# Transformer layer with delta-rule mixer, spatial gating and sixteen routed experts

A Trainium2 kernel in Tile, and a series of changes to it. Each change is traced through the code, then its result is given.

The kernel places nearly all on-chip data by hand: `reg(kb, ...)` puts a buffer at a kilobyte offset inside one slab, and many buffers reuse the same bytes at different times. Weights and activations are split into a high and a low part, and most of the large products are built from three matmuls per step, accumulated in one PSUM tile. After the mixer, a list of short steps interleaves the output projection, the first layer norm, the router logits and the ranking of tokens per expert. Each expert then works on up to 128 token rows in one of five `XG` buffers, and a conditional block handles tokens whose rank reaches `CAP`. Dependencies on bytes are tracked and turned into semaphores by the framework, while `K` keeps chosen instructions in code order on their engine.

## The inputs

The reference program's inputs, by name, type and shape:

~~~text
x: float32 [1, 512, 1024]
w_in: float32 [1, 1024, 8208]
conv_w: float32 [1, 4, 3072]
a_log: float32 [1, 8]
dt_bias: float32 [1, 8]
dn_norm_g: float32 [1, 128]
w_dn_out: float32 [1, 1024, 1024]
sgu_ln_g: float32 [1, 1024]
sgu_ln_b: float32 [1, 1024]
spatial_w: float32 [1, 8, 128, 128]
spatial_b: float32 [1, 8, 128]
w_sgu_out: float32 [1, 1024, 1024]
w_out: float32 [1, 1024, 1024]
ln1_g: float32 [1, 1024]
ln1_b: float32 [1, 1024]
router_group_w: float32 [1, 1024, 4]
router_group_b: float32 [1, 4]
router_expert_w: float32 [1, 1024, 16]
router_expert_b: float32 [1, 16]
expert_w_gate: float32 [1, 16, 1024, 256]
expert_w_up: float32 [1, 16, 1024, 256]
expert_w_down: float32 [1, 16, 256, 1024]
ln2_g: float32 [1, 1024]
ln2_b: float32 [1, 1024]
~~~

## The kernel

This version passes the check below. Parts that the changes do not touch are left out, as marked.

~~~python
import math
from collections import deque
from contextlib import ExitStack
import numpy as np
import concourse.bass as bass
import concourse.tile as tile
from concourse import mybir
from concourse._compat import with_exitstack
F32 = mybir.dt.float32
F32R = mybir.dt.float32r
F16 = mybir.dt.float16
BF16 = mybir.dt.bfloat16
I32 = mybir.dt.int32
AF = mybir.ActivationFunctionType
ALU = mybir.AluOpType
AX = mybir.AxisListType
D = 1024
S = 512
NT = 4
H = 8
KT = 8
NE = 16
FF = 256
ALPHA = 2.0 ** 0.25
LN_EPS = 1e-5
NORM_EPS = 1e-6
NEG = -1e30
CAP = 128
NBLK = S // CAP
COLS = {"q": 0, "k": 1024, "v": 2048, "z": 3072, "ab": 4096, "u": 4112, "vs": 5136, "gdn": 6160, "gsgu": 7184}
@with_exitstack
def body(ctx: ExitStack, tc: tile.TileContext, P: dict, out):
    nc = tc.nc
    V, A, G, T, SP = nc.vector, nc.scalar, nc.gpsimd, nc.tensor, nc.sync
    psA = ctx.enter_context(tc.tile_pool(name="psA", bufs=4, space=bass.MemoryType.PSUM))
    psB = ctx.enter_context(tc.tile_pool(name="psB", bufs=4, space=bass.MemoryType.PSUM))
    dram = ctx.enter_context(tc.tile_pool(name="dram", bufs=1, space=bass.MemoryType.DRAM))
    AKB = 196
    CKB = 11.75
    n_all = int((AKB + CKB) * 256)
    first = nc.sbuf_base
    slab = nc.alloc_sbuf_tensor("slab", [128, n_all], F32)
    base = -(-first // 32) * 32
    uid = [0]
    def place(off, n, dt, parts=128):
        uid[0] += 1
        return nc.alloc_sbuf_tensor_at(f"r{uid[0]}", [parts, n], dt, offset=base + off * 4).ap()
    def shaped(ap, shape):
        names = "abcd"[:len(shape)]
        if len(shape) == 1:
            return ap
        return ap.rearrange(f"p ({' '.join(names)}) -> p {' '.join(names)}", **{n: v for n, v in zip(names[1:], shape[1:])})
    def reg(kb, *shape, dt=F32):
        n = int(np.prod(shape))
        o = int(round(kb * 256))
        assert o + n <= n_all, (kb, shape)
        return shaped(place(o, n, dt), shape)
    def regr(kb, *shape):
        return reg(kb, *shape, dt=F32R)
    def both(kb, *shape):
        return reg(kb, *shape), regr(kb, *shape)
    f_ = lambda ap: ap.bitcast(F32)
    def pa():
        t = psA.tile([128, 512], F32, name="pa")
        return t
    def pb():
        t = psB.tile([128, 512], F32, name="pb")
        return t
    def v3(ap, b=128):
        return ap.rearrange("p (a b) -> p a b", b=b)
    coff = [AKB * 256]
    def carve(off, shape, dt, parts=128):
        half = dt in (F16, BF16)
        n = int(np.prod(shape))
        w = (n + 1) // 2 if half else n
        assert off + w <= n_all, (off, shape)
        return shaped(place(off, n, dt, parts), shape), off + -(-w // 8) * 8
    def cst(*shape, dt=F32, parts=128):
        ap, coff[0] = carve(coff[0], shape, dt, parts)
        return ap
    def temps(kb, limit_kb):
        o = [int(kb * 256)]
        def get(*shape, dt=F32, parts=128):
            ap, o[0] = carve(o[0], shape, dt, parts)
            assert o[0] <= limit_kb * 256, (kb, o)
            return ap
        return get
# ... lines 88 to 92 left out
    def bcast(src_ap, n):
        return bass.AP(tensor=src_ap.tensor, offset=src_ap.offset, ap=[[0, 128], [1, n]])
    def brow(al, src_ap, n):
        t = al(n)
        SP.dma_start(t, bcast(src_ap, n))
        return t
    XR = reg(104, NT, D)
    XHI = regr(0, KT, S)
    XLO = regr(16, KT, S)
    x_in = P["x"][0].rearrange("(i p) d -> p i d", p=128)
    def xload(n):
        SP.dma_start(XR[:, :, n * 256:n * 256 + 256], x_in[:, :, n * 256:n * 256 + 256])
    xload(0)
    w_in = P["w_in"][0]
    K = tc.keep_in_program_order
    WRAW = [32, 40, 48]
    WHI = [56, 64]
    wcnt = [0]
    def split(raw, lo, hi, eng=V, pin=lambda ins: ins):
        pin(A.activation(hi, raw, AF.Copy))
        pin(eng.tensor_tensor(lo, raw, f_(hi), ALU.subtract))
# ... lines 114 to 128 left out
        def __init__(self, aps):
            self.aps, self.kn = aps, aps[0].shape[1]
        def __getitem__(self, ix):
            p, k, c = ix
            return self.aps[k // self.kn][p, k % self.kn, c]
    def wload(src, fetched=None, pin=lambda ins: ins):
        parts, i = fetched or wfetch(src)
        kn, n = parts[0][0].shape[1:]
        his = [regr(WHI[i % 2] + m * 8 / len(parts), kn, n) for m in range(len(parts))]
        for (raw, lo), hi in zip(parts, his):
            split(raw, lo, hi, V, pin)
        return Pieces(his), Pieces([lo for _, lo in parts])
    def wcol(name, cch):
        return w_in[:, COLS[name] + cch * 256:COLS[name] + (cch + 1) * 256]
    def whalf(src, cg, kh):
        return src[kh * 512:kh * 512 + 512, cg * 512:cg * 512 + 512]
# ... lines 145 to 166 left out
    V.memset(ones, 1.0)
    def warm(n):
        p = pb()
        for _ in range(n):
            K(T.matmul(p[:, 0:128], ones, ones, start=True, stop=True))
    def xturn(k):
        p = pb()
        for i in range(NT):
            K(T.transpose(p[:, i * 128:(i + 1) * 128], XR[:, i, k * 128:(k + 1) * 128], ident))
        K(A.activation(XHI[:, k, :], p, AF.Copy))
        K(V.tensor_tensor(XLO[:, k, :], p, f_(XHI[:, k, :]), ALU.subtract))
    def mm3(o, lh, ll, rh, rl, first, last, pin=lambda ins: ins):
        pin(T.matmul(o, lh, rh, start=first, stop=False))
        pin(T.matmul(o, lh, rl, start=False, stop=False))
        pin(T.matmul(o, ll, rh, start=False, stop=last))
    def chan_tile(w, j, rh=None, rl=None, pin=lambda ins: ins):
        whi, wlo = w
        p = pa()
        for k in range(KT):
            mm3(p, whi[:, k, j * 128:(j + 1) * 128], wlo[:, k, j * 128:(j + 1) * 128],
                XHI[:, k, :] if rh is None else rh(k), XLO[:, k, :] if rl is None else rl(k),
                k == 0, k == KT - 1, pin)
        return p
    def tok_half(p, w, i, kh, lh=None, ll=None, cs=slice(0, 512), pin=lambda ins: ins, ks=range(4)):
        whi, wlo = w
        ts = slice(i * 128, (i + 1) * 128)
        for k in ks:
            mm3(p, (XHI if lh is None else lh)[:, kh * 4 + k, ts], (XLO if ll is None else ll)[:, kh * 4 + k, ts],
                whi[:, k, cs], wlo[:, k, cs], kh + k == 0, kh == 1 and k == 3, pin)
    def tok_group(src, cg, use):
        ps = []
        for kh in range(2):
            w = wload(whalf(src, cg, kh))
            for i in range(NT):
                if kh == 0:
                    ps.append(pa())
                tok_half(ps[i], w, i, kh)
                if kh == 1:
                    use(i, ps[i])
    Z = reg(168, NT, D)
    def z_use(cg, pin=lambda ins: ins):
        return lambda i, p: pin(A.activation(Z[:, i, cg * 512:(cg + 1) * 512], p, AF.Silu))
    warm(8)
    pz = [pa() for _ in range(NT)]
    def z_first(w, kh, m):
        for i in range(NT):
            tok_half(pz[i], w, i, kh, pin=K, ks=range(2 * m, 2 * m + 2))
# ... lines 214 to 228 left out
    HC = (H, NT)
# ... lines 230 to 288 left out
    gcd = dram.tile([32, 128], F32, name="gcd")
    SP.dma_start(gcd, gcT)
    QK = reg(136, NT, H, 128)
    DM = QK
    KTr = reg(72, H, S)
    QTr = reg(88, H, S)
    VT = reg(104, NT, H, 128)
    AT = reg(120, NT, H, 128)
    XM = reg(152, NT, H, 128)
    YM = AT
    CONV = [192, 194]
    ccnt = [0]
    def scratch(*shape):
        ccnt[0] += 1
        return reg(CONV[ccnt[0] % 2], *shape)
    def conv_silu(p, n, dst):
        acc = scratch(S)
        wc = lambda j: colT[:, j * 24 + n:j * 24 + n + 1]
        A.activation(acc, p, AF.Copy, scale=wc(3))
        for s in (1, 2, 3):
            V.scalar_tensor_tensor(acc[:, s:], p[:, :S - s], wc(3 - s), acc[:, s:], op0=ALU.mult, op1=ALU.add)
        return A.activation(dst, acc, AF.Silu)
# ... lines 311 to 316 left out
    def a_matrix(h):
        p = pkk[h]
        for c in range(NT):
            V.scalar_tensor_tensor(AT[:, c, h], p[:, c * 128:(c + 1) * 128], fk[:, h, c:c + 1], DM[:, c, h],
                                   op0=ALU.mult, op1=ALU.mult)
# ... lines 322 to 351 left out
    PRD = reg(160, 256)
    XD = reg(184, 32, 32)
    XDT = reg(188, 32, 32)
    dA = dram.tile([4, 32, 32, 32], F32, name="dA")
    dX = dram.tile([4, 32, 32, 32], F32, name="dX")
    dY = dram.tile([4, 32, 32, 32], F32, name="dY")
# ... lines 358 to 425 left out
    def block_level(n, c, hs):
        qm, ym = XM[:, c, hs, 0:n], YM[:, c, hs, 128 - n:128]
        p = pb()
        for u in range(4):
            T.matmul(p[:n, u * n:(u + 1) * n], qm[:, u], ym[:, u], start=True, stop=True)
        pv = v3(p[:n, 0:4 * n], n)
        if n == 96:
            V.tensor_tensor(ym[:n], ym[:n], pv, ALU.subtract)
        elif hs.start:
            A.activation(ym[:n], pv, AF.Copy, scale=-1.0)
        else:
            V.tensor_scalar(ym[:n], pv, -1.0, None, op0=ALU.mult)
# ... lines 438 to 462 left out
    SS = reg(184, H, 128)
    QS = reg(188, H, 128)
    KD = reg(192, H, 128)
    B128 = lambda ap: ap[:, :, None].to_broadcast([128, 4, 128])
    for c in range(NT):
# ... lines 468 to 475 left out
        for hh in range(2):
            hs = slice(hh * 4, hh * 4 + 4)
            if c > 0:
# ... lines 479 to 488 left out
                for u in range(4):
                    h = hh * 4 + u
                    A.activation(QS[:, h], p[:, u * 128:(u + 1) * 128], AF.Copy, scale=Gc[:, h, c:c + 1])
            p = pb()
            for u in range(4):
# ... lines 494 to 511 left out
            else:
                A.activation(QK[:, c, hs], v3(p), AF.Copy)
    UG = [both(152 + 2 * gi, S) for gi in range(8)]
    for cch in range(4):
# ... lines 516 to 519 left out
    def rsqrt(y, t, a):
        n = t.shape[1]
        yi, ti = y.bitcast(I32), t.bitcast(I32)
        V.tensor_scalar(yi, ti, 1, None, op0=ALU.logical_shift_right)
        V.tensor_tensor(yi, magic.to_broadcast([128, n]), yi, ALU.subtract)
        for _ in range(3):
            V.tensor_tensor(a, y, y, ALU.mult)
            V.scalar_tensor_tensor(a, a, -0.5, t, op0=ALU.mult, op1=ALU.mult)
            V.scalar_tensor_tensor(y, a, 1.5, y, op0=ALU.add, op1=ALU.mult)
    OHI = regr(72, NT, H, 128)
    OLO = regr(88, NT, H, 128)
    ms, ory, ort = cst(NT, H), cst(NT, H), cst(NT, H)
    early.append(coff[0])
    for c in range(NT):
        for h in range(H):
# ... lines 535 to 540 left out
        for hh in range(2):
            hs = slice(hh * 4, hh * 4 + 4)
            p = pb()
            for u in range(4):
                T.transpose(p[:, u * 128:(u + 1) * 128], QK[:, c, hh * 4 + u], ident)
            A.activation(OHI[:, c, hs], v3(p), AF.Copy, scale=ngc_)
            V.scalar_tensor_tensor(OLO[:, c, hs], v3(p), ngc_, f_(OHI[:, c, hs]), op0=ALU.mult, op1=ALU.subtract)
    VS = reg(104, NT, D)
    for cg in range(2):
        tok_group(w_in[:, COLS["vs"]:COLS["vs"] + D], cg,
                  lambda i, p: A.activation(VS[:, i, cg * 512:(cg + 1) * 512], p, AF.Gelu))
    WSR = reg(120, 8, 128)
    WST = reg(124, 8, 128)
    EG = reg(128, 8, 128)
# ... lines 555 to 557 left out
    for hh in range(2):
        p = pb()
        for u in range(4):
            T.transpose(p[:, u * 128:(u + 1) * 128], WSR[:, hh * 4 + u], ident)
        A.activation(WST[:, hh * 4:hh * 4 + 4], v3(p), AF.Copy)
    SP.dma_start(EG.rearrange("p a b -> p (a b)"), bcast(P["spatial_b"][0], 1024))
    for hh in range(2):
# ... lines 565 to 572 left out
    def ln_part(ap, i, n, parts):
        w = D // parts
        V.bn_stats(st[:, i, n], ap[:, n * w:(n + 1) * w])
    def rstd_steps(c):
        yi = rst.bitcast(I32)
        V.tensor_scalar(yi[:, c], lnt.bitcast(I32)[:, c], 1, None, op0=ALU.logical_shift_right)
        V.tensor_tensor(yi[:, c], magic, yi[:, c], ALU.subtract)
        V.tensor_scalar(lnt[:, c], lnt[:, c], -0.5, None, op0=ALU.mult)
        for _ in range(3):
            V.tensor_scalar(lna[:, c], rst[:, c], rst[:, c], lnt[:, c], op0=ALU.mult, op1=ALU.mult)
            V.tensor_scalar(rst[:, c], lna[:, c], 1.5, rst[:, c], op0=ALU.add, op1=ALU.mult)
    def ln_stats(i, parts):
        V.bn_aggr(mv[:, i], st[:, i, 0:parts])
        c = slice(i, i + 1)
        V.tensor_scalar(lnt[:, c], mv[:, i, 1:2], LN_EPS, None, op0=ALU.add)
        rstd_steps(c)
        V.scalar_tensor_tensor(nmr[:, c], mv[:, i, 0:1], -1.0, rst[:, c], op0=ALU.mult, op1=ALU.mult)
# ... lines 590 to 594 left out
    GHI = regr(136, 8, S)
    SG = [reg(188, 4, 128), reg(190, 4, 128)]
    SIG = [reg(184, S), reg(186, S)]
    w1 = wload(wcol("gdn", 0))
    first_gates, done = [], []
    for j in range(2):
        first_gates.append(chan_tile(w1, j, pin=lambda ins: done.append(ins) or ins))
        A.activation(SIG[j], first_gates[j], AF.Sigmoid)
    for gi in range(8):
        p = pb()
        with tc.issue_after(done[23].ins):
            for i in range(NT):
                T.matmul(p[:, i * 128:(i + 1) * 128], VS[:, i, gi * 128:(gi + 1) * 128], WST[:, gi], start=True,
# ... lines 608 to 612 left out
        G.tensor_tensor(u_, u_, s_.rearrange("p a b -> p (a b)"), ALU.mult)
        A.activation(GHI[:, gi], u_, AF.Copy)
        V.tensor_tensor(gl_, u_, f_(GHI[:, gi]), ALU.subtract)
    YHI = regr(104, 8, S)
    YLO = regr(168, 8, S)
    YT = [reg(188, S), reg(190, S)]
    HT = reg(120, NT, D)
    for i in range(NT):
        SP.dma_start(HT[:, i, :], x_in[:, i, :])
    for cch in range(4):
        cols = slice(cch * 256, (cch + 1) * 256)
# ... lines 624 to 637 left out
        for j in range(2):
# ... lines 639 to 641 left out
            G.tensor_tensor(YT[j], YT[j], SIG[j], ALU.add)
            A.activation(YHI[:, n], YT[j], AF.Copy)
            V.tensor_tensor(YLO[:, n], YT[j], f_(YHI[:, n]), ALU.subtract)
    GR_RAW = [0, 8, 16, 24, 72, 80, 88, 96, 136, 144, 152, 160, 104, 112, 64, 176]
    GR_HI = [56, 32, 40, 48]
    order = []
    for e in range(NE + 1):
        if e < NE:
            order += [(e, 0), (e, 1)]
        if e > 0:
            order.append((e - 1, 2))
    raws, ready = {}, {}
    free, at, nload, last_load = deque(GR_RAW), {}, [0], [None]
    def eload():
        n = nload[0]
        if n >= len(order):
            return
        nload[0] += 1
        e, part = order[n]
        kb = at[n] = free.popleft()
        if part < 2:
            raw, lo = both(kb, 4, 512)
            ks = slice(part * 512, part * 512 + 512)
            SP.dma_start(raw[:, :, 0:FF], P["expert_w_gate"][0][e][ks].rearrange("(k p) f -> p k f", p=128))
            SP.dma_start(raw[:, :, FF:512], P["expert_w_up"][0][e][ks].rearrange("(k p) f -> p k f", p=128))
        else:
            raw, lo = both(kb, 2, D)
            last_load[0] = SP.dma_start(raw, P["expert_w_down"][0][e].rearrange("(k p) d -> p k d", p=128))
        raws[order[n]] = raw, lo
    def esplit(n, later=False):
        if n >= len(order):
            return
        e, part = order[n]
        raw, lo = raws[order[n]]
        kb = GR_HI[n % len(GR_HI)]
        hi = regr(kb, 4, 512) if part < 2 else regr(kb, 2, D)
        ready[order[n]] = hi, lo
        halves = (slice(0, 2), slice(2, 4)) if part < 2 else (slice(0, 1), slice(1, 2))
        for s in halves:
            K(A.activation(hi[:, s], raw[:, s], AF.Copy))
        def rest():
            for s in halves:
                K(V.tensor_tensor(lo[:, s], raw[:, s], f_(hi[:, s]), ALU.subtract))
        if later:
            return rest
        rest()
    LNR = reg(184, 2, D)
    def ln_rows(gname, bname, dst):
        SP.dma_start(dst[:, 0], bcast(P[gname][0], D))
        SP.dma_start(dst[:, 1], bcast(P[bname][0], D))
# ... lines 692 to 694 left out
    SP.dma_start(wr[:, :, 4:20], P["router_expert_w"][0].rearrange("(k p) n -> p k n", p=128))
    late = temps(early[0] / 256, early[1] / 256)
    rb = late(20)
    SP.dma_start(rb[:, 0:4], bcast(P["router_group_b"][0], 4))
# ... lines 699 to 712 left out
    def out_half(cg, i, kh, cs=slice(0, 512)):
        if kh == 0:
            po[cg, i] = pa()
        p = po[cg, i][:, 0:cs.stop - cs.start]
        tok_half(p, wq[cg, kh], i, kh, YHI, YLO, cs, *([K] if cg else []))
        if kh == 1:
            hc = HT[:, i, cg * 512 + cs.start:cg * 512 + cs.stop]
            V.scalar_tensor_tensor(hc, hc, ALPHA, p, op0=ALU.mult, op1=ALU.add)
            V.bn_stats(st[:, i, cg + (cs.start > 0)], hc)
    for cg in range(2):
        for kh in range(2):
            wq[cg, kh] = wload(whalf(wo, cg, kh))
            if cg == 0:
                for i in range(NT):
                    out_half(0, i, kh)
    for n in range(12):
        eload()
    hD = dram.tile([S, D], F32, name="hD")
    lg = late(NT, 20)
    lgT = late(128, parts=20)
    lgb = late(20)
    rt = temps(48, 54)
    jp2 = rt(128, dt=I32)
    G.iota(jp2, pattern=[[1, 128]], base=0, channel_multiplier=-1)
    upper_s = late(128, dt=BF16)
    V.tensor_scalar(upper_s, jp2, 0.0, None, op0=ALU.is_gt)
    ones_b = late(128, dt=BF16)
    V.memset(ones_b, 1.0)
    iof, irb, pid = late(16), late(128, dt=BF16), late(1)
    G.iota(iof, pattern=[[1, 16]], base=0, channel_multiplier=0, allow_small_or_imprecise_dtypes=True)
    G.iota(irb, pattern=[[1, 128]], base=0, channel_multiplier=0, allow_small_or_imprecise_dtypes=True)
    G.iota(pid, pattern=[[0, 1]], base=0, channel_multiplier=1, allow_small_or_imprecise_dtypes=True)
    below, places = late(4, 4), late(2, 4)
    G.iota(below, pattern=[[1, 4], [-1, 4]], base=0, channel_multiplier=0, allow_small_or_imprecise_dtypes=True)
    V.tensor_scalar(below, below, 0.0, None, op0=ALU.is_gt)
    G.iota(places, pattern=[[1, 2], [1, 4]], base=-3, channel_multiplier=0, allow_small_or_imprecise_dtypes=True)
    eps1 = late(1)
    G.memset(eps1, LN_EPS)
    lns = late(NT)
    A.activation(lns[:, 0:1], eps1, AF.Sqrt)
    PT = [reg(192 + n, 2, 128) for n in range(4)]
    RO = reg(54, NT, 2, 128, dt=BF16)
    EO, EA, rk2 = cst(NT, 2, 16), cst(NT, 16, dt=BF16), cst(NT, 2)
    TE = late(NT, 2, 2, 16, dt=BF16)
    cmp, ra, rb_, oh2, s16 = rt(5, 4, 4), rt(5, 4), rt(5, 4), rt(2, 5, 4), rt(16)
    def normalize(i, w):
        a, b = HT[:, i, 0:w], HT[:, i, w:D]
        A.activation(b, b, AF.Identity, scale=rst[:, i:i + 1], bias=nmr[:, i:i + 1])
        G.tensor_tensor(b, b, LNR[:, 0, w:D], ALU.mult)
        G.tensor_tensor(b, b, LNR[:, 1, w:D], ALU.add)
        V.scalar_tensor_tensor(a, a, rst[:, i:i + 1], LNR[:, 1, 0:w], op0=ALU.mult, op1=ALU.add)
    ptc, plg, ptl = [0], [], {}
    def transposes(i, cch):
        p = pb()
        for u in range(2):
            k = cch * 2 + u
            K(T.transpose(p[:, u * 128:(u + 1) * 128], HT[:, i, k * 128:(k + 1) * 128], ident))
        ptl[i, cch] = PT[ptc[0] % 4]
        ptc[0] += 1
        A.activation(ptl[i, cch], v3(p[:, 0:256]), AF.Copy)
    def logits_part(i, cch):
        if not plg:
            plg.append(pa())
        lp = plg[0][32 * i:32 * i + 20, 0:128]
        for u in range(2):
            k = cch * 2 + u
            K(T.matmul(lp, wrg[:, k, :], ptl[i, cch][:, u], start=k == 0, stop=k == KT - 1))
        if cch == 3:
            A.activation(lgT, lp, AF.Copy)
    def rank_one_hot(ro, rk, i):
        for n in range(2):
            V.tensor_scalar(ro[:, i, n], irb, rk[:, i, n:n + 1], None, op0=ALU.is_equal)
    def finish(i):
        w = 384 if i < NT - 1 else D
        plt[i] = pb()
# ... lines 788 to 791 left out
        V.tensor_scalar(lnt[:, c], mv[:, i, 1:2], -0.5, -0.5 * LN_EPS, op0=ALU.mult, op1=ALU.add)
        a, b = HT[:, i, 0:w], HT[:, i, w:D]
        V.scalar_tensor_tensor(a, a, mv[:, i, 0:1], LNR[:, 0, 0:w], op0=ALU.subtract, op1=ALU.mult)
        V.reciprocal(rst[:, c], lns[:, c])
        V.tensor_scalar(lna[:, c], rst[:, c], rst[:, c], lnt[:, c], op0=ALU.mult, op1=ALU.mult)
# ... lines 797 to 802 left out
        V.scalar_tensor_tensor(a, a, rst[:, i:i + 1], LNR[:, 1, 0:w], op0=ALU.mult, op1=ALU.add)
        stored[i] = SP.dma_start(hD[i * 128:(i + 1) * 128], HT[:, i])
    def choose(i):
        V.scalar_tensor_tensor(lgb, gsb[:, 0], nmr[:, i:i + 1], gsb[:, 1], op0=ALU.mult, op1=ALU.add)
        V.scalar_tensor_tensor(lg[:, i], plt[i][:, :20], rst[:, i:i + 1], lgb, op0=ALU.mult, op1=ALU.add)
# ... lines 808 to 811 left out
        V.tensor_tensor(cmp, cmp, below[:, None].to_broadcast(full), ALU.mult)
        V.tensor_reduce(ra, cmp, axis=AX.X, op=ALU.add)
        V.tensor_reduce(rb_, cmp.rearrange("p g j k -> p g k j"), axis=AX.X, op=ALU.add)
        V.tensor_tensor(ra, ra, rb_, ALU.subtract)
        V.tensor_tensor(oh2, ra[:, None].to_broadcast([128, 2, 5, 4]),
                        places[:, :, None].to_broadcast([128, 2, 5, 4]), ALU.is_le)
        goh = oh2[:, 0, 0, :, None].to_broadcast([128, 4, 4])
        V.tensor_tensor(gj(EA[:, i]), oh2[:, 1, 1:5], goh, ALU.mult)
        V.tensor_tensor(gj(EO[:, i, 0]), oh2[:, 0, 1:5], goh, ALU.mult)
        V.tensor_tensor(EO[:, i, 1], EA[:, i], EO[:, i, 0], ALU.subtract)
    def ranks(i):
        p = pb()
        for m in range(i + 1):
            K(T.matmul(p[:, 0:16], upper_s if m == i else ones_b, EA[:, m], start=m == 0, stop=m == i))
        for n in range(2):
            V.scalar_tensor_tensor(s16, EO[:, i, n], 1.0, p[:, 0:16], op0=ALU.mult, op1=ALU.mult,
                                   accum_out=rk2[:, i, n:n + 1])
        rank_one_hot(RO, rk2, i)
        V.tensor_scalar(TE[:, i, :, 0], EO[:, i], float(128 * i), None, op0=ALU.mult)
        V.tensor_scalar(TE[:, i, :, 1], EO[:, i], pid, None, op0=ALU.mult)
    stored, plt = {}, {}
    for step in """c0a t00 t10 t01 c0b l00 l10 l01 t11 t20 t30 c1a l11 l20 l30 t02 t03 t21 t31 c1b l02 l03 l21 l31 c2a f0 g0 t12
                   t13 c2b l12 l13 r0 e0a f1 g1 t22 t23 e0b l22 l23 r1 e1a f2 t32 e1b g2 l32 r2
                   t33 l33 f3 g3 w8 r3""".split():
        kind, v = step[0], [int(x) for x in step[1:3] if x.isdigit()]
        if kind == "c":
            out_half(1, v[0], int(step[2] == "b"))
        elif kind == "e":
            out_half(1, NT - 1, int(step[2] == "b"), slice(v[0] * 256, v[0] * 256 + 256))
        else:
            {"t": transposes, "l": logits_part, "f": finish, "g": choose, "r": ranks, "w": warm}[kind](*v)
    eload()
    with tc.issue_after(stored[NT - 1].ins):
        eload()
    nxt = [2]
    def splits(n=1):
        for _ in range(n):
            esplit(nxt[0])
            nxt[0] += 1
    NL = 12
    sli, idx, gsl = cst(NT, 2, dt=I32), cst(16, dt=I32), cst(16)
    rke = cst(NE - NL, NT)
    rkv = rke.rearrange("p e i -> p i e")
    def rank_tokens(dst, ro):
        p = pb()
        for i in range(NT):
            for n in range(2):
                for m in range(2):
                    K(T.matmul(p[:, 0:16], ro[:, i, n], TE[:, i, n, m], start=i + n + m == 0,
                               stop=i == NT - 1 and n + m == 2))
        V.tensor_copy(dst, p[:, 0:16])
    p = pb()
    for i in range(NT):
        K(T.matmul(p[:, 0:16], ones_b, EA[:, i], start=i == 0, stop=i == NT - 1))
    rank_tokens(idx, RO)
    cmx = rt(1)
    V.tensor_reduce(cmx, p[:, 0:16], axis=AX.X, op=ALU.max)
    cmi = cst(1, dt=I32)
    rks = V.tensor_copy(cmi, cmx)
    XG = [reg(o, D) for o in (184, 188, 192, 0, 4)]
    def gather(e):
        if e < NE:
            return G.indirect_dma_start(out=XG[e % 5], out_offset=None, in_=hD,
                                        in_offset=bass.IndirectOffsetOnAxis(ap=idx[:, e:e + 1], axis=0))
    earlier = esplit(0, True)
    gather(0)
    second = gather(1)
    gt = cst(NT, 2)
    ge, pg, gm = rt(NT, 4), rt(NT), rt(NT)
    ml, e2, t1, eid, s32 = rt(NT, 2), rt(NT), rt(NT), cst(NT, 2), rt(NT, 2, 16)
    with tc.issue_after(rks.ins):
        V.tensor_reduce(gm, lg[:, :, 0:4], axis=AX.X, op=ALU.max)
        V.tensor_tensor(ge, lg[:, :, 0:4], gm[:, :, None].to_broadcast([128, NT, 4]), ALU.subtract)
        A.activation(ge, ge, AF.Exp)
        V.tensor_reduce(pg, ge, axis=AX.X, op=ALU.add)
        V.tensor_scalar(pg, pg, ALPHA, None, op0=ALU.mult)
        V.tensor_tensor(s32, EO, lg[:, :, None, 4:20].to_broadcast([128, NT, 2, 16]), ALU.mult)
        V.tensor_reduce(ml, s32, axis=AX.X, op=ALU.add)
        V.tensor_tensor(e2, ml[:, :, 1], ml[:, :, 0], ALU.subtract)
        A.activation(e2, e2, AF.Exp)
        V.scalar_tensor_tensor(t1, e2, 1.0, pg, op0=ALU.add, op1=ALU.mult)
        V.reciprocal(gt[:, :, 0], t1)
        V.tensor_tensor(gt[:, :, 1], gt[:, :, 0], e2, ALU.mult)
        V.tensor_tensor(s32, EO, iof[:, None, None, :].to_broadcast([128, NT, 2, 16]), ALU.mult)
        V.tensor_reduce(eid, s32, axis=AX.X, op=ALU.add)
    yO = dram.tile([(NBLK - 1) * NE * CAP, D], F32, name="yO")
    iD = dram.tile([NE * (NBLK - 1), CAP, 1], I32, name="iD")
    with tc.issue_after(second.ins):
        most = nc.values_load(cmi[0:1, 0:1], min_val=0, max_val=S,
                              skip_runtime_bounds_check_because="a count of tokens")
    gto = cst(NT, 2)
    with tc.If(most > CAP):
        OW, OX, OXT, OY = reg(40, 2048), reg(192, D), reg(48, KT, 128), reg(192, D)
        OS, OFT = reg(52, FF), reg(53, FF)
        ORO = reg(48, NT, 2, 128, dt=BF16)
        oidx, ork, oi = cst(NBLK - 1, 16, dt=I32), cst(NT, 2), cst(1, dt=I32)
        V.tensor_scalar(gto, rk2, float(CAP), None, op0=ALU.is_ge)
        V.tensor_tensor(gto, gt, gto, ALU.mult)
        for b in range(1, NBLK):
            V.tensor_scalar(ork, rk2, float(CAP * b), None, op0=ALU.subtract)
            for i in range(NT):
                rank_one_hot(ORO, ork, i)
            rank_tokens(oidx[:, b - 1], ORO)
            SP.dma_start(iD.rearrange("(e b) p o -> p b (e o)", b=NBLK - 1)[:, b - 1], oidx[:, b - 1])
        with tc.For_i(0, NE, 1) as eo:
            wex = lambda nm, r: P[nm][0][bass.ds(eo, 1)].rearrange("o (k p) f -> p (o k) f", p=128)[:, r]
            for b in range(1, NBLK):
                SP.dma_start(oi, iD[bass.ds(eo * (NBLK - 1) + (b - 1), 1)].rearrange("b p o -> p (b o)"))
                G.indirect_dma_start(out=OX, out_offset=None, in_=hD,
                                     in_offset=bass.IndirectOffsetOnAxis(ap=oi[:, 0:1], axis=0))
                for hh in range(2):
                    p = pb()
                    for u in range(4):
                        k = hh * 4 + u
                        T.transpose(p[:, u * 128:(u + 1) * 128], OX[:, k * 128:(k + 1) * 128], ident)
                    V.tensor_copy(OXT[:, hh * 4:hh * 4 + 4], v3(p))
                p = pa()
                OGU = OW.rearrange("p (k f) -> p k f", f=512)
                for hh in range(2):
                    ks = slice(hh * 4, hh * 4 + 4)
                    SP.dma_start(OGU[:, :, 0:FF], wex("expert_w_gate", ks))
                    SP.dma_start(OGU[:, :, FF:512], wex("expert_w_up", ks))
                    for k in range(4):
                        T.matmul(p, OXT[:, hh * 4 + k], OGU[:, k], start=hh + k == 0, stop=hh * 4 + k == KT - 1)
                A.activation(OS, p[:, 0:FF], AF.Silu)
                V.tensor_tensor(OS, OS, p[:, FF:512], ALU.mult)
                p = pb()
                for f in range(2):
                    T.transpose(p[:, f * 128:(f + 1) * 128], OS[:, f * 128:(f + 1) * 128], ident)
                V.tensor_copy(OFT, p[:, 0:256])
                OD = OW.rearrange("p (k d) -> p k d", d=D)
                SP.dma_start(OD, wex("expert_w_down", slice(0, 2)))
                for n in range(2):
                    p = pa()
                    ns = slice(n * 512, (n + 1) * 512)
                    for f in range(2):
                        T.matmul(p, OFT[:, f * 128:(f + 1) * 128], OD[:, f, ns], start=f == 0, stop=f == 1)
                    V.tensor_copy(OY[:, ns], p)
                SP.dma_start(yO[bass.ds(eo * ((NBLK - 1) * CAP) + (b - 1) * CAP, CAP)], OY)
        osl, oslf = cst(NT, 2, dt=I32), cst(NT, 2)
        V.tensor_scalar(oslf, rk2, float(-CAP), 0.0, op0=ALU.add, op1=ALU.max)
        V.scalar_tensor_tensor(oslf, eid, float((NBLK - 1) * CAP), oslf, op0=ALU.mult, op1=ALU.add)
        V.tensor_copy(osl, oslf)
        for i in range(NT):
            for n in range(2):
                G.indirect_dma_start(out=OX, out_offset=None, in_=yO,
                                     in_offset=bass.IndirectOffsetOnAxis(ap=osl[:, i, n:n + 1], axis=0))
                V.scalar_tensor_tensor(HT[:, i], OX, gto[:, i, n:n + 1], HT[:, i], op0=ALU.mult, op1=ALU.add)
    A.activation(gto[:, 0, 0:1], ones[:, 0:1], AF.Silu)
    SGB = cst(FF)
    later = esplit(1, True)
    behind = V.memset(gto[:, 0, 1:2], 0.0)
    with tc.issue_after(behind.ins):
        earlier()
        K(V.memset(SGB[0:4], 0.0))
        GE, GB = cst(NT, 2, 16), cst(NT, 2, 3, 16, dt=BF16)
        V.tensor_tensor(GE, EO, gt[:, :, :, None].to_broadcast([128, NT, 2, 16]), ALU.mult)
        for n in range(3):
            V.tensor_copy(GB[:, :, :, n], GE)
            if n < 2:
                V.tensor_tensor(GE, GE, GB[:, :, :, n], ALU.subtract)
        ZROW = NL * CAP
        slf, ovr = cst(NT, 2), cst(NT, 2)
        V.tensor_scalar(ovr, rk2, float(CAP), None, op0=ALU.is_ge)
        V.scalar_tensor_tensor(slf, eid, float(CAP), rk2, op0=ALU.mult, op1=ALU.add)
        V.scalar_tensor_tensor(slf, ovr, float(ZROW), slf, op0=ALU.mult, op1=ALU.add)
        V.tensor_scalar(sli, slf, float(ZROW), None, op0=ALU.min)
        rs4 = cst(NT, NE - NL, 2)
        V.tensor_tensor(rs4.rearrange("p i e n -> p i n e"), EO[:, :, :, NL:NE],
                        rk2[:, :, :, None].to_broadcast([128, NT, 2, NE - NL]), ALU.mult)
        V.tensor_reduce(rkv, rs4, axis=AX.X, op=ALU.add)
        V.scalar_tensor_tensor(rkv, EA[:, :, NL:NE], -1.0, rkv, op0=ALU.add, op1=ALU.add)
    XGH, XGL = regr(168, KT, 128), regr(172, KT, 128)
    FHH = cst(2, 128, dt=F32R)
    FHL = carve(mixer_only, (2, 128), F32R)[0]
    yD = dram.tile([ZROW + 1, D], F32, name="yD")
    Y_LAST, yo = [], {}
    E0 = 3
    def store(e):
        SP.dma_start(yD[e * CAP:(e + 1) * CAP], yo[e])
    OHT = [regr(o, S) for o in (188, 190, 192, 194)]
    def turn(e, hh):
        if e >= NE:
            return
        p = pb()
        for u in range(4):
            k = hh * 4 + u
            K(T.transpose(p[:, u * 128:(u + 1) * 128], XG[e % 5][:, k * 128:(k + 1) * 128], ident))
        hs = slice(hh * 4, hh * 4 + 4)
        K(A.activation(XGH[:, hs], v3(p), AF.Copy))
        K(V.tensor_tensor(XGL[:, hs], v3(p), f_(XGH[:, hs]), ALU.subtract))
    pgu = {}
    used, owed, kept = [0], [0], deque()
    def release():
        n = used[0]
        used[0] += 1
        if n == 0:
            return
        if owed[0]:
            owed[0] -= 1
            kept.extend((at[n], at[n] + 4))
        else:
            free.append(at[n])
            eload()
    def kmm3(*args):
        K(T.matmul(args[0], args[1], args[3], start=args[5], stop=False))
        K(T.matmul(args[0], args[1], args[4], start=False, stop=False))
        K(T.matmul(args[0], args[2], args[3], start=False, stop=args[6]))
    def gate_up(e, part):
        if e >= NE:
            return
        if part == 0:
            pgu[e] = pa()
        wh, wl = ready[(e, part)]
        for k in range(4):
            kk = part * 4 + k
            kmm3(pgu[e], XGH[:, kk], XGL[:, kk], wh[:, k], wl[:, k], kk == 0, kk == KT - 1)
        release()
    def down(e, n):
        wh, wl = ready[(e, 2)]
        p = pa()
        ns = slice(n * 512, (n + 1) * 512)
        for f in range(2):
# ... lines 1035 to 1038 left out
        if e >= NL:
            if n == 0:
                kb = free.popleft()
                Y_LAST.append((regr(kb, D), regr(kb + 4, D)))
            yh, yl = Y_LAST[e - NL]
            K(A.activation(yh[:, ns], p, AF.Copy, scale=w_))
            K(V.scalar_tensor_tensor(yl[:, ns], p, w_, f_(yh[:, ns]), op0=ALU.mult, op1=ALU.subtract))
            return
        if n == 0:
            yo[e] = reg(kept.popleft(), D) if e >= E0 else XG[(e + 2) % 5]
        K(A.activation(yo[e][:, ns], p, AF.Copy, scale=w_))
        if n == 1 and e < E0:
            store(e)
    def swiglu(e):
        if e < NE:
            K(A.activation(SGB, pgu[e][:, 0:FF], AF.Silu))
            K(V.tensor_tensor(SGB, SGB, pgu[e][:, FF:512], ALU.mult))
    acc = {}
    def rows_of_last(i, n, ms, pool=pb):
        if ms[0] == 0:
            acc[i, n] = pool()
        for m in ms:
            for y in Y_LAST[m]:
                K(T.matmul(acc[i, n], OHT[m][:, i * 128:(i + 1) * 128], y[:, n * 512:(n + 1) * 512],
                           start=m == 0 and y is Y_LAST[m][0], stop=m == NE - NL - 1 and y is Y_LAST[m][1]))
    EPS2 = LN_EPS / ALPHA ** 2
    eps2 = cst(1)
    G.memset(eps2, EPS2)
    eload()
    gather(2)
    zeros = K(SP.dma_start(yD[ZROW:ZROW + 1].rearrange("o (a b) -> (o a) b", b=FF), SGB[0:4]))
    with tc.issue_after(zeros.ins):
        eload()
    later()
# ... lines 1073 to 1075 left out
    gate_up(0, 0)
    gather(3)
    gather(4)
    p = pb()
    for i in range(NT):
        for n in range(2):
            T.matmul(p[:, 0:48], RO[:, i, n], GB[:, i, n].rearrange("p a b -> p (a b)"),
                     start=i + n == 0, stop=i == NT - 1 and n == 1)
    V.tensor_copy(gsl, p[:, 0:16])
# ... lines 1085 to 1092 left out
    rkD = dram.tile([(NE - NL) * NT, 128], BF16, name="rkD")
    p = pb()
    T.transpose(p[:(NE - NL) * NT, :128], rke.rearrange("p e i -> p (e i)"), ident)
    rkT = cst(128, parts=(NE - NL) * NT, dt=BF16)
    A.activation(rkT, p[:(NE - NL) * NT, :128], AF.Copy)
    SP.dma_start(rkD, rkT)
    for e in range(NE):
        if E0 <= e < NL and (e == E0 or not (e - E0) % 2 == 0):
            owed[0] += 1
        gate_up(e + 1, 0)
        if e == NE - 2:
            LNR2 = reg(free.pop(), 2, D)
            ln_rows("ln2_g", "ln2_b", LNR2)
        if e < NE - 2:
            splits()
        p = pb()
        for f in range(2):
            K(T.transpose(p[:, f * 128:(f + 1) * 128], SGB[:, f * 128:(f + 1) * 128], ident))
        K(A.activation(FHH, v3(p[:, 0:256]), AF.Copy))
        K(V.tensor_tensor(FHL, v3(p[:, 0:256]), f_(FHH), ALU.subtract))
        turn(e + 2, 0)
        if e == NE - 1:
            for n in range(2):
                K(V.tensor_tensor(HT[:, 0], HT[:, 0], YG[0][n], ALU.add))
            rows_of_last(1, 0, (0, 1))
        gate_up(e + 1, 1)
        splits()
        turn(e + 2, 1)
        if e <= E0:
            gather(e + 5)
        if e == E0:
            gather(e + 6)
        if e >= E0:
            gather(e + 7)
        if e == E0:
            kept_rk = kept.popleft()
            OHR = reg(kept_rk, NE - NL, NT, 128, dt=BF16)
            SP.dma_start(OHR, bass.AP(tensor=rkD.tensor, offset=rkD.offset,
                                      ap=[[0, 128], [NT * 128, NE - NL], [128, NT], [1, 128]]))
        swiglu(e + 1)
        splits()
        down(e, 0)
        down(e, 1)
        if e == NE - 2:
            rows_of_last(0, 0, (0, 1))
            rows_of_last(0, 1, (0, 1))
        if NL - 2 <= e < NE - 2:
            m = e - NL + 2
            K(V.tensor_scalar(OHT[m], OHR[:, m].rearrange("p i t -> p (i t)"), pid, None, op0=ALU.is_equal))
        if e == NL:
            with tc.issue_after(last_load[0].ins):
                for m in range(E0, NL):
                    store(m)
        if e == NE - 3:
            YG = [yo[m] for m in range(E0, NL)] + [reg(kept_rk, D)]
# ... lines 1148 to 1150 left out
            YG = [YG[i * 2:i * 2 + 2] for i in range(NT)]
            for i in range(NT):
                for n in range(2):
                    K(G.indirect_dma_start(out=YG[i][n], out_offset=None, in_=yD,
                                           in_offset=bass.IndirectOffsetOnAxis(ap=sli[:, i, n:n + 1], axis=0)))
            for i in range(1, NT):
                for n in range(2):
                    if i + n > 1:
                        K(G.tensor_tensor(HT[:, i], HT[:, i], YG[i][n], ALU.add))
    out_v = out.rearrange("b (i p) d -> p (b i) d", p=128)
    lsm, lnm, lss, lsd = cst(NT, 2), cst(NT), cst(NT), cst(NT)
    K(A.activation(lsd[:, 0:1], eps2, AF.Sqrt))
    JUNK, HA = reg(56, D), reg(32, NT, D)
    def total(i):
        for n in range(2):
            h_ = HT[:, i, n * 512:(n + 1) * 512]
            K(V.scalar_tensor_tensor(h_, acc[i, n], 1.0, h_, op0=ALU.mult, op1=ALU.add, accum_out=lsm[:, i, n:n + 1]))
        K(V.tensor_scalar(lnm[:, i:i + 1], lsm[:, i, 0:1], lsm[:, i, 1:2], -1.0 / D, op0=ALU.add, op1=ALU.mult))
        K(A.activation(JUNK, HT[:, i], AF.Square, bias=lnm[:, i:i + 1], accum_out=lss[:, i:i + 1]))
        K(A.activation(lsd[:, i:i + 1], lss[:, i:i + 1], AF.Sqrt, scale=1.0 / D, bias=eps2))
    def inv_std(i):
        c = slice(i, i + 1)
        K(V.tensor_scalar(lnt[:, c], lss[:, c], -0.5 / D, -0.5 * EPS2, op0=ALU.mult, op1=ALU.add))
        K(V.reciprocal(rst[:, c], lsd[:, c]))
        K(V.tensor_scalar(lna[:, c], rst[:, c], rst[:, c], lnt[:, c], op0=ALU.mult, op1=ALU.mult))
        K(V.tensor_scalar(rst[:, c], lna[:, c], 1.5, rst[:, c], op0=ALU.add, op1=ALU.mult))
        K(V.tensor_tensor(nmr[:, c], lnm[:, c], rst[:, c], ALU.mult))
    def half1(i, w):
        K(V.scalar_tensor_tensor(HA[:, i, 0:w], HT[:, i, 0:w], lnm[:, i:i + 1], LNR2[:, 0, 0:w], op0=ALU.add, op1=ALU.mult))
    def half2(i, w):
        a, b = HA[:, i, 0:w], HT[:, i, w:D]
        K(A.activation(b, b, AF.Identity, scale=rst[:, i:i + 1], bias=nmr[:, i:i + 1]))
        K(V.scalar_tensor_tensor(a, a, rst[:, i:i + 1], LNR2[:, 1, 0:w], op0=ALU.mult, op1=ALU.add))
        K(G.tensor_tensor(b, b, LNR2[:, 0, w:D], ALU.mult))
        K(G.tensor_tensor(b, b, LNR2[:, 1, w:D], ALU.add))
        SP.dma_start(out_v[:, i, 0:w], a)
        SP.dma_start(out_v[:, i, w:D], b)
# ... lines 1188 to 1191 left out
    ALL = tuple(range(NE - NL))
# ... lines 1193 to 1205 left out
_INS = ["x", "w_in", "conv_w", "a_log", "dt_bias", "dn_norm_g", "w_dn_out", "sgu_ln_g", "sgu_ln_b", "spatial_w",
        "spatial_b", "w_sgu_out", "w_out", "ln1_g", "ln1_b", "router_group_w", "router_group_b", "router_expert_w",
        "router_expert_b", "expert_w_gate", "expert_w_up", "expert_w_down", "ln2_g", "ln2_b"]
def kernel(**inputs):
# ... lines 1210 to 1213 left out
    for name in _INS:
        a = np.ascontiguousarray(inputs[name])
        arrays[f"in_{name}_dram"] = a
        params[name] = nc.dram_tensor(f"in_{name}_dram", a.shape, mybir.dt.from_np(a.dtype), kind="ExternalInput").ap()
    out = nc.dram_tensor("out_0_dram", (1, S, D), F32, kind="ExternalOutput").ap()
# ... lines 1219 to 1223 left out
~~~

## The check

Each version is built for the chip and then run in the instruction-level simulator with its race detector on. The run must end, and the outputs must be finite and agree with the reference within bounds. A version can fail by a data race (a PSUM bank conflict among them), a semaphore race, a deadlock, NaN or inf, wrong values, a read of memory that it has not written, or a refusal by the build. The simulator fills memory that was never written with NaN and refuses most reads of bytes that still belong to an earlier tile. Tile gives a tile its slot at its first write; tiles of one tag take their slots in the order in which the code first writes them, while other ready work may be reordered; a deadlock over slots is found when the kernel is built.

## Change 1, to the kernel above

~~~diff
--- before.py
+++ after.py
@@ -731,7 +731,7 @@
     lg = late(NT, 20)
     lgT = late(128, parts=20)
     lgb = late(20)
-    rt = temps(48, 54)
+    rt = temps(48, 52)
     jp2 = rt(128, dt=I32)
     G.iota(jp2, pattern=[[1, 128]], base=0, channel_multiplier=-1)
     upper_s = late(128, dt=BF16)
@@ -754,6 +754,7 @@
     RO = reg(54, NT, 2, 128, dt=BF16)
     EO, EA, rk2 = cst(NT, 2, 16), cst(NT, 16, dt=BF16), cst(NT, 2)
     TE = late(NT, 2, 2, 16, dt=BF16)
+    OH0 = reg(52, NT, 128)
     cmp, ra, rb_, oh2, s16 = rt(5, 4, 4), rt(5, 4), rt(5, 4), rt(2, 5, 4), rt(16)
     def normalize(i, w):
         a, b = HT[:, i, 0:w], HT[:, i, w:D]
@@ -827,19 +828,27 @@
             V.scalar_tensor_tensor(s16, EO[:, i, n], 1.0, p[:, 0:16], op0=ALU.mult, op1=ALU.mult,
                                    accum_out=rk2[:, i, n:n + 1])
         rank_one_hot(RO, rk2, i)
+        V.tensor_scalar(OH0[:, i], RO[:, i, 0], EO[:, i, 0, 0:1], None, op0=ALU.mult)
+        V.scalar_tensor_tensor(OH0[:, i], RO[:, i, 1], EO[:, i, 1, 0:1], OH0[:, i], op0=ALU.mult, op1=ALU.add)
         V.tensor_scalar(TE[:, i, :, 0], EO[:, i], float(128 * i), None, op0=ALU.mult)
         V.tensor_scalar(TE[:, i, :, 1], EO[:, i], pid, None, op0=ALU.mult)
+    p0 = []
+    def dispatch(i):
+        for n in range(2):
+            if i == 0:
+                p0.append(pa())
+            K(T.matmul(p0[n], OH0[:, i], HT[:, i, n * 512:(n + 1) * 512], start=i == 0, stop=i == NT - 1))
     stored, plt = {}, {}
     for step in """c0a t00 t10 t01 c0b l00 l10 l01 t11 t20 t30 c1a l11 l20 l30 t02 t03 t21 t31 c1b l02 l03 l21 l31 c2a f0 g0 t12
                    t13 c2b l12 l13 r0 e0a f1 g1 t22 t23 e0b l22 l23 r1 e1a f2 t32 e1b g2 l32 r2
-                   t33 l33 f3 g3 w8 r3""".split():
+                   t33 l33 f3 g3 d0 d1 d2 r3 d3""".split():
         kind, v = step[0], [int(x) for x in step[1:3] if x.isdigit()]
         if kind == "c":
             out_half(1, v[0], int(step[2] == "b"))
         elif kind == "e":
             out_half(1, NT - 1, int(step[2] == "b"), slice(v[0] * 256, v[0] * 256 + 256))
         else:
-            {"t": transposes, "l": logits_part, "f": finish, "g": choose, "r": ranks, "w": warm}[kind](*v)
+            {"t": transposes, "l": logits_part, "f": finish, "g": choose, "r": ranks, "d": dispatch}[kind](*v)
     eload()
     with tc.issue_after(stored[NT - 1].ins):
         eload()
@@ -852,6 +861,9 @@
     sli, idx, gsl = cst(NT, 2, dt=I32), cst(16, dt=I32), cst(16)
     rke = cst(NE - NL, NT)
     rkv = rke.rearrange("p e i -> p i e")
+    XG = [reg(o, D) for o in (184, 188, 192, 0, 4)]
+    K(A.activation(XG[0][:, 0:512], p0[0], AF.Copy))
+    K(V.tensor_copy(XG[0][:, 512:D], p0[1]))
     def rank_tokens(dst, ro):
         p = pb()
         for i in range(NT):
@@ -868,13 +880,11 @@
     V.tensor_reduce(cmx, p[:, 0:16], axis=AX.X, op=ALU.max)
     cmi = cst(1, dt=I32)
     rks = V.tensor_copy(cmi, cmx)
-    XG = [reg(o, D) for o in (184, 188, 192, 0, 4)]
     def gather(e):
         if e < NE:
             return G.indirect_dma_start(out=XG[e % 5], out_offset=None, in_=hD,
                                         in_offset=bass.IndirectOffsetOnAxis(ap=idx[:, e:e + 1], axis=0))
     earlier = esplit(0, True)
-    gather(0)
     second = gather(1)
     gt = cst(NT, 2)
     ge, pg, gm = rt(NT, 4), rt(NT), rt(NT)
@@ -895,7 +905,7 @@
         V.tensor_tensor(s32, EO, iof[:, None, None, :].to_broadcast([128, NT, 2, 16]), ALU.mult)
         V.tensor_reduce(eid, s32, axis=AX.X, op=ALU.add)
     yO = dram.tile([(NBLK - 1) * NE * CAP, D], F32, name="yO")
-    iD = dram.tile([NE * (NBLK - 1), CAP, 1], I32, name="iD")
+    iD = dram.tile([(NBLK - 1) * NE, CAP, 1], I32, name="iD")
     with tc.issue_after(second.ins):
         most = nc.values_load(cmi[0:1, 0:1], min_val=0, max_val=S,
                               skip_runtime_bounds_check_because="a count of tokens")
@@ -904,19 +914,20 @@
         OW, OX, OXT, OY = reg(40, 2048), reg(192, D), reg(48, KT, 128), reg(192, D)
         OS, OFT = reg(52, FF), reg(53, FF)
         ORO = reg(48, NT, 2, 128, dt=BF16)
-        oidx, ork, oi = cst(NBLK - 1, 16, dt=I32), cst(NT, 2), cst(1, dt=I32)
+        oidx, ork, oi = cst(16, dt=I32), cst(NT, 2), cst(1, dt=I32)
         V.tensor_scalar(gto, rk2, float(CAP), None, op0=ALU.is_ge)
         V.tensor_tensor(gto, gt, gto, ALU.mult)
-        for b in range(1, NBLK):
-            V.tensor_scalar(ork, rk2, float(CAP * b), None, op0=ALU.subtract)
+        V.tensor_copy(ork, rk2)
+        with tc.For_i(0, NBLK - 1, 1) as bo:
+            V.tensor_scalar(ork, ork, float(CAP), None, op0=ALU.subtract)
             for i in range(NT):
                 rank_one_hot(ORO, ork, i)
-            rank_tokens(oidx[:, b - 1], ORO)
-            SP.dma_start(iD.rearrange("(e b) p o -> p b (e o)", b=NBLK - 1)[:, b - 1], oidx[:, b - 1])
+            rank_tokens(oidx, ORO)
+            SP.dma_start(iD[bass.ds(bo * NE, NE)].rearrange("e p o -> p (e o)"), oidx)
         with tc.For_i(0, NE, 1) as eo:
             wex = lambda nm, r: P[nm][0][bass.ds(eo, 1)].rearrange("o (k p) f -> p (o k) f", p=128)[:, r]
-            for b in range(1, NBLK):
-                SP.dma_start(oi, iD[bass.ds(eo * (NBLK - 1) + (b - 1), 1)].rearrange("b p o -> p (b o)"))
+            with tc.For_i(0, NBLK - 1, 1) as bo:
+                SP.dma_start(oi, iD[bass.ds(bo * NE + eo, 1)].rearrange("b p o -> p (b o)"))
                 G.indirect_dma_start(out=OX, out_offset=None, in_=hD,
                                      in_offset=bass.IndirectOffsetOnAxis(ap=oi[:, 0:1], axis=0))
                 for hh in range(2):
@@ -947,7 +958,7 @@
                     for f in range(2):
                         T.matmul(p, OFT[:, f * 128:(f + 1) * 128], OD[:, f, ns], start=f == 0, stop=f == 1)
                     V.tensor_copy(OY[:, ns], p)
-                SP.dma_start(yO[bass.ds(eo * ((NBLK - 1) * CAP) + (b - 1) * CAP, CAP)], OY)
+                SP.dma_start(yO[bass.ds(eo * ((NBLK - 1) * CAP) + bo * CAP, CAP)], OY)
         osl, oslf = cst(NT, 2, dt=I32), cst(NT, 2)
         V.tensor_scalar(oslf, rk2, float(-CAP), 0.0, op0=ALU.add, op1=ALU.max)
         V.scalar_tensor_tensor(oslf, eid, float((NBLK - 1) * CAP), oslf, op0=ALU.mult, op1=ALU.add)
~~~

The change builds expert 0's input with one-hot matmuls from `OH0` and `HT` into `p0` instead of `gather(0)`, and turns the overflow block loops into `For_i` loops. Two things are to be checked: whether `XG[0]` receives expert 0's token rows from final `OH0` and `HT` values, and whether `oidx`, `ork` and the `iD` rows agree between the two loops on every `bo`.

`ranks(i)` writes `OH0[:, i]` from `RO` and column 0 of `EO`: a 1.0 at column r where the token chose expert 0 with rank r below 128. The steps put `f0` to `f3` and `r0` to `r2` before `d0 d1 d2`, and `r3` before `d3`. `finish(i)` ends by storing `HT[:, i]` to `hD`, so for every slot that a token fills the product picks the row a gather would fetch. `p0[0]` and `p0[1]` fill one bank each, so neither start flag clears the other's bits (the Trainium skill, PSUM — Partial Sum Buffer). Two copies write all 1024 columns of `XG[0]`. `OH0` occupies 52 to 54, between `rt` (504 words from 48) and `RO` at 54. That range lies in the third `WRAW` entry, 48 to 56, where the passing kernel already writes `rt` buffers and `RO` during the same steps, so no weights that a later step reads lie there.

`ork` begins as `rk2` and loses 128 per trip, giving `rk2` less 128, 256 and 384. `oidx` goes to the 16 `iD` rows from `bo * NE`, and a back-edge barrier precedes its next write. The second loop reads row `bo * NE + eo`, which is column `eo` of that `oidx`.

Verdict: it passes the check.

Result: the version passed the check.

## Change 2, on top of change 1

~~~diff
--- before.py
+++ after.py
@@ -754,7 +754,7 @@
     RO = reg(54, NT, 2, 128, dt=BF16)
     EO, EA, rk2 = cst(NT, 2, 16), cst(NT, 16, dt=BF16), cst(NT, 2)
     TE = late(NT, 2, 2, 16, dt=BF16)
-    OH0 = reg(52, NT, 128)
+    OH0 = reg(56, NT, 128)
     cmp, ra, rb_, oh2, s16 = rt(5, 4, 4), rt(5, 4), rt(5, 4), rt(2, 5, 4), rt(16)
     def normalize(i, w):
         a, b = HT[:, i, 0:w], HT[:, i, w:D]
~~~

The change moves the one-hot buffer `OH0` from offset 52 to offset 56. Two things are to be checked: whether no `hi` weights placed through `WHI` in those bytes are still to be read by `out_half` once `ranks(0)` writes `OH0`, and whether every `dispatch` read of `OH0` comes before `esplit(0, True)` writes its `hi` at `GR_HI[0]`.

`wq[1, 0]` and `wq[1, 1]` are both loaded before the step loop, and the later steps read the two in turn, so their 8 KB `hi` sets fill both entries of `WHI`, and one lies at 56 to 64. `OH0[:, 0]` is 128 words from 56: that set's row k = 0, columns 0 to 127. The steps run `r0 e0a f1 g1 t22 t23 e0b`. `ranks(0)` writes `OH0[:, 0]`; then `e0a` and `e0b` call `out_half` for token block 3 with `kh` 0 and 1 and columns 0 to 255, and `tok_half` reads `whi[:, k, cs]` from k = 0. The step whose half sits at 56 reads a weight buffer whose row k = 0 has lost columns 0 to 127 to `OH0`, and that read is refused. On a chip those weights would be one-hot values.

`d0` to `d3` are traced before `esplit(0, True)`, whose `hi` at `GR_HI[0]` = 56 overlaps `OH0`, so that write waits for them. The second place holds; the first does not.

Verdict: it reads memory that it has not written, or goes out of bounds.

Result: the version read memory that it had not written, or went out of bounds.

~~~text
RuntimeError: Attempt to read data for sbuf tensor r271_4194 (id: 277) accessed memory that's potentially conflicting with
  - r321_4282 (line 47, id: 327)
~~~

## Change 3, on top of change 1

~~~diff
--- before.py
+++ after.py
@@ -914,20 +914,19 @@
         OW, OX, OXT, OY = reg(40, 2048), reg(192, D), reg(48, KT, 128), reg(192, D)
         OS, OFT = reg(52, FF), reg(53, FF)
         ORO = reg(48, NT, 2, 128, dt=BF16)
-        oidx, ork, oi = cst(16, dt=I32), cst(NT, 2), cst(1, dt=I32)
+        oidx, ork, oi = cst(NBLK - 1, 16, dt=I32), cst(NT, 2), cst(1, dt=I32)
         V.tensor_scalar(gto, rk2, float(CAP), None, op0=ALU.is_ge)
         V.tensor_tensor(gto, gt, gto, ALU.mult)
-        V.tensor_copy(ork, rk2)
-        with tc.For_i(0, NBLK - 1, 1) as bo:
-            V.tensor_scalar(ork, ork, float(CAP), None, op0=ALU.subtract)
+        for b in range(1, NBLK):
+            V.tensor_scalar(ork, rk2, float(CAP * b), None, op0=ALU.subtract)
             for i in range(NT):
                 rank_one_hot(ORO, ork, i)
-            rank_tokens(oidx, ORO)
-            SP.dma_start(iD[bass.ds(bo * NE, NE)].rearrange("e p o -> p (e o)"), oidx)
+            rank_tokens(oidx[:, b - 1], ORO)
+            SP.dma_start(iD.rearrange("(e b) p o -> p b (e o)", b=NBLK - 1)[:, b - 1], oidx[:, b - 1])
         with tc.For_i(0, NE, 1) as eo:
             wex = lambda nm, r: P[nm][0][bass.ds(eo, 1)].rearrange("o (k p) f -> p (o k) f", p=128)[:, r]
-            with tc.For_i(0, NBLK - 1, 1) as bo:
-                SP.dma_start(oi, iD[bass.ds(bo * NE + eo, 1)].rearrange("b p o -> p (b o)"))
+            for b in range(1, NBLK):
+                SP.dma_start(oi, iD[bass.ds(eo * (NBLK - 1) + (b - 1), 1)].rearrange("b p o -> p (b o)"))
                 G.indirect_dma_start(out=OX, out_offset=None, in_=hD,
                                      in_offset=bass.IndirectOffsetOnAxis(ap=oi[:, 0:1], axis=0))
                 for hh in range(2):
@@ -958,7 +957,7 @@
                     for f in range(2):
                         T.matmul(p, OFT[:, f * 128:(f + 1) * 128], OD[:, f, ns], start=f == 0, stop=f == 1)
                     V.tensor_copy(OY[:, ns], p)
-                SP.dma_start(yO[bass.ds(eo * ((NBLK - 1) * CAP) + bo * CAP, CAP)], OY)
+                SP.dma_start(yO[bass.ds(eo * ((NBLK - 1) * CAP) + (b - 1) * CAP, CAP)], OY)
         osl, oslf = cst(NT, 2, dt=I32), cst(NT, 2)
         V.tensor_scalar(oslf, rk2, float(-CAP), 0.0, op0=ALU.add, op1=ALU.max)
         V.scalar_tensor_tensor(oslf, eid, float((NBLK - 1) * CAP), oslf, op0=ALU.mult, op1=ALU.add)
~~~

The change unrolls the overflow block loops again in Python, with `oidx` holding all blocks, `ork` computed from `rk2`, and `iD` rows ordered by expert. Two things are to be checked: whether the rearranged `iD` write and the read at `eo * (NBLK - 1) + (b - 1)` name the same row, and whether `oi`, `OX`, `OW` and `OY` are reused across the unrolled blocks only after their last readers.

`iD` has 48 rows. `iD.rearrange("(e b) p o -> p b (e o)", b=NBLK - 1)[:, b - 1]` selects rows `e * 3 + (b - 1)`, and the store puts `oidx[p, b - 1, e]` at element p of each. The load reads row `eo * 3 + (b - 1)`, so `oi` holds the tokens of expert `eo` in block `b`. Each block has its own 16 columns of `oidx`, and `ork` is `rk2` less 128, 256 or 384.

Within one trip of `eo` the three blocks are traced in order, and tracked dependencies order accesses to the same bytes. The gather reads `oi`, and the next load of `oi` waits for it. The transposes read `OX` at 192 before `V.tensor_copy(OY[:, ns], p)` writes those bytes, and the next gather into 192 waits for the completed store of `OY`. The `OD` matmuls read `OW` before the next gate and up loads refill it. The back edge is a full barrier, so block 3 of one trip ends before block 1 of the next begins.

Verdict: it passes the check.

Result: the version passed the check.

## Change 4, to the kernel above

~~~diff
--- before.py
+++ after.py
@@ -874,7 +874,6 @@
             return G.indirect_dma_start(out=XG[e % 5], out_offset=None, in_=hD,
                                         in_offset=bass.IndirectOffsetOnAxis(ap=idx[:, e:e + 1], axis=0))
     earlier = esplit(0, True)
-    gather(0)
     second = gather(1)
     gt = cst(NT, 2)
     ge, pg, gm = rt(NT, 4), rt(NT), rt(NT)
~~~

The change deletes the call `gather(0)` and leaves the other gathers as they are. Two things are to be checked: whether `XG[0]` holds expert 0's token rows when `turn` reads it for that expert, and whether `idx` and the rows of `hD` are complete before `second = gather(1)`, now the first gather issued, reads them.

`turn` transposes `XG[e % 5]`, so expert 0 is read from `XG[0]`, 4 KB at 184 to 188. The first gather left that targets this buffer is `gather(5)`, called by the loop at `e == 0`, after the printed `gate_up(0, 0)` has used expert 0's turned rows. Those bytes were last filled through `LNR = reg(184, 2, D)`: `finish(3)`, with `w` equal to `D`, multiplies by `LNR[:, 0, 0:w]`, exactly 184 to 188. They are written and finite, so no NaN arises. Instead all 128 slots of expert 0 receive the one layer-norm row that `bcast` laid on every partition. `store(0)` puts the expert's output in `yD` rows 0 to 127, and `sli` points each token that chose expert 0 with a rank below `CAP` at one of those rows.

`gather(1)` reads `idx`, written by `rank_tokens(idx, RO)`, and `hD`, written by the four `stored` DMAs. All are traced before it, so it carries its own waits on them and this place holds. The first place leaves wrong values in the output.

Verdict: it gives wrong values.

Result: the version gave wrong values.

~~~text
output 0 (1, 512, 1024): relative error 4.163e-02 (under 2e-2 is asked for); farthest at (0, 280, 916): -0.9868237972259521 for -2.1049187183380127
~~~

## Change 5, on top of change 1

~~~diff
--- before.py
+++ after.py
@@ -731,7 +731,7 @@
     lg = late(NT, 20)
     lgT = late(128, parts=20)
     lgb = late(20)
-    rt = temps(48, 52)
+    rt = temps(48, 54)
     jp2 = rt(128, dt=I32)
     G.iota(jp2, pattern=[[1, 128]], base=0, channel_multiplier=-1)
     upper_s = late(128, dt=BF16)
@@ -880,11 +880,13 @@
     V.tensor_reduce(cmx, p[:, 0:16], axis=AX.X, op=ALU.max)
     cmi = cst(1, dt=I32)
     rks = V.tensor_copy(cmi, cmx)
+    XG = [reg(o, D) for o in (184, 188, 192, 0, 4)]
     def gather(e):
         if e < NE:
             return G.indirect_dma_start(out=XG[e % 5], out_offset=None, in_=hD,
                                         in_offset=bass.IndirectOffsetOnAxis(ap=idx[:, e:e + 1], axis=0))
     earlier = esplit(0, True)
+    gather(0)
     second = gather(1)
     gt = cst(NT, 2)
     ge, pg, gm = rt(NT, 4), rt(NT), rt(NT)
~~~

The change restores `gather(0)` after the one-hot dispatch, defines `XG` a second time at the same offsets, and raises the limit of `rt` to 54. Two things are to be checked: whether the gather's write to the new `XG[0]` is ordered after the copies from `p0` into the earlier `XG[0]`, and whether no `rt` buffer shares bytes with `OH0` while it is live.

The copies from `p0` write the first `XG` list: `A.activation` fills columns 0 to 511 and `V.tensor_copy` columns 512 to 1023. The second list is bound afterwards at the same offsets, and `gather`, `turn` and `down` look up `XG` when called, so they use the second. `gather(0)` writes all 1024 columns at 184 to 188. Both copies are traced earlier on those bytes, so the tracked write-after-write dependency makes the gather wait for the scalar and vector engines. It also waits for `idx` and the four stores into `hD`. `turn` then reads what its own tensor received, the rows of expert 0's tokens.

`OH0` covers 52 to 54. `rt` starts at 48 and rounds each size up to 8 words: `jp2` 128, `cmp` 80, `ra` and `rb_` 24 each, `oh2` 40, `s16` 16, then `cmx` through `t1` 64 and `s32` 128. The sum is 504 words, so `rt` ends below 50. The limit of 54 only loosens an assertion and moves no buffer.

Verdict: it passes the check.

Result: the version passed the check.
